# A change to a kernel

A Trainium2 kernel in raw Bass. Each change is traced through the code before it is run; then its result is given, and at the end why.

## The inputs

From the reference program:

~~~python
D_MODEL = 2048
BATCH = 1
SEQ = 512
DEPTH = 1
CHUNK = 64
Q_BLOCK = 128
N_HEADS = 16
Q_LORA = 512
KV_LORA = 512
QK_NOPE = 128
QK_ROPE = 64
V_HEAD = 128
MLA_WIDTH = N_HEADS * V_HEAD
ROPE_THETA = 10000.0
LRU_WIDTH = D_MODEL
LRU_BLOCKS = 16
LRU_BLOCK_DIM = LRU_WIDTH // LRU_BLOCKS
CONV_K = 4
LRU_C = 8.0
PLE_DIM = 256
EPS = 1e-6
IN_SIZES = (Q_LORA, KV_LORA, QK_ROPE, MLA_WIDTH, LRU_WIDTH, LRU_WIDTH, D_MODEL, D_MODEL)
IN_TOTAL = sum(IN_SIZES)
IN_SPLITS = tuple(int(s) for s in np.cumsum(IN_SIZES)[:-1])
kernel_name = "hybrid_mla_rglru_gated_merge"
_drawn_inputs = setup_inputs
def setup_inputs(seed: int = 0) -> dict:
    key = jax.random.key(seed)
    ks = jax.random.split(key, 32)
    f32 = jnp.float32
    def nrm(k, shape, fan_in):
        return jax.random.normal(k, shape, f32) * (fan_in ** -0.5)
    def gain(k, shape):
        return 1.0 + 0.02 * jax.random.normal(k, shape, f32)
    x = jax.random.normal(ks[0], (BATCH, SEQ, D_MODEL), f32)
    p = jax.random.normal(ks[1], (DEPTH, BATCH, SEQ, PLE_DIM), f32)
    offset = jax.random.randint(ks[2], (BATCH, 1), 0, 4096, dtype=jnp.int32)
    positions = offset + jnp.arange(SEQ, dtype=jnp.int32)[None, :]
    u = jax.random.uniform(ks[3], (DEPTH, LRU_WIDTH), f32, 0.9, 0.999)
    a0 = u ** (1.0 / LRU_C)
    lru_lambda = jnp.log(a0) - jnp.log1p(-a0)
    return {
        "x": x,
        "p": p,
        "positions": positions,
        "attn_norm": gain(ks[4], (DEPTH, D_MODEL)),
        "w_in": nrm(ks[5], (DEPTH, D_MODEL, IN_TOTAL), D_MODEL),
        "q_a_norm": gain(ks[6], (DEPTH, Q_LORA)),
        "w_q_b": nrm(ks[7], (DEPTH, Q_LORA, N_HEADS * (QK_NOPE + QK_ROPE)), Q_LORA),
        "kv_a_norm": gain(ks[8], (DEPTH, KV_LORA)),
        "w_kv_b": nrm(ks[9], (DEPTH, KV_LORA, N_HEADS * (QK_NOPE + V_HEAD)), KV_LORA),
        "conv_w": nrm(ks[10], (DEPTH, CONV_K, LRU_WIDTH), CONV_K),
        "conv_b": 0.01 * jax.random.normal(ks[11], (DEPTH, LRU_WIDTH), f32),
        "w_rg": nrm(ks[12], (DEPTH, LRU_BLOCKS, LRU_BLOCK_DIM, LRU_BLOCK_DIM), LRU_BLOCK_DIM),
        "b_rg": 0.01 * jax.random.normal(ks[13], (DEPTH, LRU_WIDTH), f32),
        "w_ig": nrm(ks[14], (DEPTH, LRU_BLOCKS, LRU_BLOCK_DIM, LRU_BLOCK_DIM), LRU_BLOCK_DIM),
        "b_ig": 0.01 * jax.random.normal(ks[15], (DEPTH, LRU_WIDTH), f32),
        "lru_lambda": lru_lambda,
        "w_o_mla": nrm(ks[16], (DEPTH, MLA_WIDTH, D_MODEL), MLA_WIDTH),
        "w_o_lru": nrm(ks[17], (DEPTH, LRU_WIDTH, D_MODEL), LRU_WIDTH),
        "w_out": nrm(ks[18], (DEPTH, D_MODEL, D_MODEL), D_MODEL),
        "ple_norm": gain(ks[19], (DEPTH, D_MODEL)),
        "w_ple_gate": nrm(ks[20], (DEPTH, D_MODEL, D_MODEL), D_MODEL),
        "w_ple": nrm(ks[21], (DEPTH, PLE_DIM, D_MODEL), PLE_DIM),
        "final_norm": gain(ks[22], (D_MODEL,)),
    }
def setup_inputs(seed=0):
    import zlib
    import numpy as np
    out = dict(_drawn_inputs(seed))
    spreads = {}
    factors = {'attn_norm': 8.0,
     'q_a_norm': 8.0,
     'kv_a_norm': 8.0,
     'conv_b': 15.438,
     'b_rg': 64.0,
     'b_ig': 64.0,
     'ple_norm': 64.0,
     'final_norm': 7.988,
     'p': 3.193,
     'w_ple_gate': 4.781,
     'w_ple': 3.193}
    for name, (base, spread) in spreads.items():
        noise = np.random.default_rng([zlib.crc32(name.encode()), seed]).standard_normal(out[name].shape)
        drawn = base * np.exp(spread * noise) if base else spread * noise
        out[name] = __import__('jax').numpy.asarray(drawn.astype(out[name].dtype))
    for name, factor in factors.items():
        out[name] = (out[name] * factor).astype(out[name].dtype)
    return out
~~~

## The kernel

This version passes the check below. Parts that the changes do not touch are left out, as marked.

~~~python
from contextlib import ExitStack
import numpy as np
import concourse.bass as bass
from concourse import mybir
F32 = mybir.dt.float32
F32R = mybir.dt.float32r
I32 = mybir.dt.int32
ALU = mybir.AluOpType
ACT = mybir.ActivationFunctionType
AX_X = mybir.AxisListType.X
P = 128
EPS = 1e-6
# ... lines 13 to 15 left out
QK_ROPE = 64
# ... lines 17 to 19 left out
class Chain:
    def __init__(self, eng, sem):
        self.eng, self.sem, self.n = eng, sem, 0
        self.i, self.stride, self.start = 0, 0, 0
    def __call__(self, ins, wait=True):
# ... lines 25 to 28 left out
    def enter(self, i, stride):
        self.i, self.stride, self.start = i, stride, self.n
    def leave(self, trips):
        assert self.n - self.start == self.stride, f"a body has {self.n - self.start} steps"
        self.n = self.start + self.stride * trips
        self.i, self.stride = 0, 0
def trunk_layer(nc, x, p, positions, vectors, conv_w, w_in, w_q_b, w_kv_b, w_rg, w_ig, w_o_mla, w_o_lru,
                w_out, w_ple_gate, w_ple, final_norm, rope_const, out):
    S, D = x.shape
# ... lines 38 to 40 left out
    TT = S // P
    KD = D // P
    KL = LORA // P
    KP = PLE // P
    W = 512
    NG = D // W
    RING = 4
    RAWC = 4
    SCALE = 1.0 / float(np.sqrt(QK_NOPE + QK_ROPE))
    assert S == W and TT == 4 and KD == 16 and KL == 4 and HEADS == 16 and NG == 4 and KP == 2
    COL_Q, COL_KV, COL_KR = 0, LORA, 2 * LORA
    COL_GMLA = COL_KR + QK_ROPE
    COL_U = COL_GMLA + D
    COL_GLRU = COL_U + D
# ... lines 55 to 62 stand in the diff
    C_QR = (C_M3 + 2 * RAWC, C_M3 + 4 * RAWC)
    C_ATT = C_M3 + KD + 2 * KL
    C_Y = C_ATT + NG * 3 * KL
    C_O = C_Y + 2 * NG * KD
# ... lines 67 to 81 stand in the diff
    V_CW = N1
    N2 = 4 * KD
    ple_scr = nc.dram_tensor("ple_scr", [NG, P, TT, W], F32).ap()
    sig_scr = nc.dram_tensor("sig_scr", [2 * NG, P, 4, S], F32).ap()
    gate_scr = nc.dram_tensor("gate_scr", [NG, P, 4, S], F32).ap()
    lru_scr = nc.dram_tensor("lru_scr", [NG, P, 4, S], F32).ap()
    o_scr = nc.dram_tensor("o_scr", [NG, P, 4, S], F32).ap()
    with ExitStack() as ctx:
        def sb(name, shape, dt=F32):
            return ctx.enter_context(nc.sbuf_tensor(name, shape, dt))
        def sem(name):
            return ctx.enter_context(nc.semaphore(name))
        def lay(*tensors):
# ... lines 95 to 100 stand in the diff
        stage = sb("stage", [P, 4, W])
        ident = sb("ident", [P, P])
        ones = sb("ones", [P, P])
# ... lines 104 to 116 left out
        R1, R2 = 2 * KD * S, 2 * KD * S
        hhi, hlo, xraw, sqj, praw, vrow, pthi, ptlo = lay(
            ("hhi", [P, KD, S], F32R), ("hlo", [P, KD, S], F32R),
# ... lines 120 to 125 stand in the diff
            ("xclo", [P, 4, S], F32R), ("rr", [P, 4, S], F32), ("ii", [P, 4, S], F32),
            ("gg", [P, 4, S], F32), ("sqa", [P, S], F32), ("lru_pad", [P, R2 - 4 * S - P - 25 * S], F32),
            ("graw", [P, KD, 2 * P], F32), ("gwhi", [P, 4, 2 * P], F32R), ("gwlo", [P, 4, 2 * P], F32R))
        (_, qlhi, qllo, kvhi, kvlo, cosT, sinT, latq, latkv, tsw, krz, tmp, krw, krw2, posi, _, krhi, krlo0, krlo1) = lay(
# ... lines 130 to 138 left out
        krlo = (krlo0, krlo1)
        (qnhi, qnlo, knhi, knlo, vhi, vlo, prob, pjhi, pjlo, _, _, qrf, qr) = lay(
            ("qnhi", [P, 4, S], F32R), ("qnlo", [P, 4, S], F32R),
            ("knhi", [P, 4, S], F32R), ("knlo", [P, 4, S], F32R),
            ("vhi", [P, TT, W], F32R), ("vlo", [P, TT, W], F32R),
            ("prob", [P, 10 * P], F32), ("pjhi", [P, 10 * P], F32R), ("pjlo", [P, 10 * P], F32R),
            ("att_pad", [P, R1 - 24 * S - 30 * P], F32), ("att_r2", [P, R2], F32),
# ... lines 146 to 149 left out
        x1, x1hi, mhi, mlo, x1lo = lay(
            ("x1", [P, TT, D], F32), ("x1hi", [P, KD, S], F32R),
            ("mhi", [P, KD, S], F32R), ("mlo", [P, KD, S], F32R), ("x1lo", [P, KD, S], F32R))
        _, plep, gfin = lay(("ple_r1", [P, R1], F32), ("plep", [P, NG, TT, W], F32), ("gfin", [P, D], F32))
        ps = ctx.enter_context(nc.psum_tensor("ps", [P, 8, 512], F32))
        raw_landed = [sem("raw_landed0"), sem("raw_landed1")]
# ... lines 156 to 161 stand in the diff
         pt_hi, pt_lo, vec_ready, stage_stored, sumsq_ready, root_asked, root_ready, xs_ready, h_hi,
         h_lo, sp_exp_asked, sp_exp_ready, sp_ready, gsig_ready, graw_landed, gw_hi, gw_lo, gates_done, xc_ready,
         xc_hi, xc_lo, ri_ready, decay_ready, var_ready, mult_ready, lgate_ready, lru_ready) = map(sem, (
            "hi_ready lo_ready chunk_used dve_step act_step consts_ready p_landed vec_landed turned "
            "pt_hi pt_lo vec_ready stage_stored sumsq_ready root_asked root_ready xs_ready h_hi "
# ... lines 167 to 186 stand in the diff
            return i * (i + 1) // 2 * P
        TURN = {0: (0, 0, 0), 1: (1, 0, 4 * P), 3: (1, 3 * P, 7 * P), 2: (2, 0, 8 * P)}
        TURN_BANKS = ((0, 0, 4 * P), (1, 4 * P, 4 * P), (2, 8 * P, 2 * P))
        qr_heads = qr[:].rearrange("q (u e) n -> q u e n", e=2)
        def head_rows(e):
            return slice(e * QK_ROPE, (e + 1) * QK_ROPE)
# ... lines 193 to 199 left out
        def _(sp):
            sp.dma_start(praw[:], p.rearrange("(t q) n -> q t n", q=P)).then_inc(p_landed, 16)
            def slot_free(r, i=0, stride=0):
                if r >= 2:
                    sp.wait_ge(lo_ready, i * (stride * RAWC) + (r - 1) * RAWC)
            def block_rows(w, col, j):
                return w[j * RAWC * P:(j + 1) * RAWC * P, bass.ds(col, W)].rearrange("(k q) n -> q k n", q=P)
            def load_x(t):
                sp.dma_start(xraw[:, t], x[t * P:(t + 1) * P, :]).then_inc(x_landed[t], 16)
# ... lines 209 to 216 left out
            def two_groups(c0, i, sources):
                for g, (w, col) in enumerate(sources):
                    for j in range(4):
# ... lines 220 to 229 stand in the diff
            two_groups(C_M2, 0, ((w_in, m2), (w_in, COL_Q)))
            two_groups(C_LAT + KD, 0, ((w_in, COL_KV),))
            wq = w_q_b.rearrange("(k q) (h d) -> q k h d", q=P, h=HEADS)
            wkv = w_kv_b.rearrange("(k q) (h d) -> q k h d", q=P, h=HEADS)
            for n, (what, j) in enumerate((("m", 0), ("m", 1), ("qr", 0), ("m", 2), ("qr", 1), ("m", 3))):
                r = C_M3 // RAWC + n
                slot_free(r)
                if what == "m":
                    sp.dma_start(raw[:, r % 2], block_rows(w_in, m2 + W, j)).then_inc(raw_landed[r % 2], 16)
# ... lines 239 to 252 left out
            sp.sem_inc(raw_landed[r % 2], 16 * (KL - 1))
# ... lines 254 to 259 left out
            for t in range(TT):
                sp.wait_ge(out_ready[t], 2)
                sp.dma_start(out[t * P:(t + 1) * P, :], x1[:, t]).then_inc(out_stored, 16)
            sp.wait_ge(out_stored, 16 * TT)
        @block.gpsimd
        def _(pool):
# ... lines 266 to 269 left out
            pool.wait_ge(consts_ready, 4)
            pool.affine_select(out=ident[:], in_=ident[:], compare_op=ALU.not_equal, fill=1.0, base=0,
# ... lines 272 to 282 stand in the diff
            def split(c, i=0, stride=0):
                if c >= C_END:
                    return
                if c % RAWC == 0:
                    act.wait_ge(raw_landed[c // RAWC % 2], landed(c, i, stride))
                if c >= RING:
                    act.wait_ge(chunk_used, i * stride + (c - RING + 1))
                act.activation(whi[:, c % RING], raw[:, c // RAWC % 2, c % RAWC], ACT.Copy).then_inc(hi_ready, 1)
# ... lines 291 to 294 left out
            for k in range(KP):
                act.activation(pthi[:, k], ps[:, k], ACT.Copy).then_inc(pt_hi, 1)
# ... lines 297 to 309 left out
            def ple_out(g):
                s = (g + 1) % 2
                act.wait_ge(chunk_used, (g + 1) * KP)
                for m in range(TT):
                    ins = act.activation(ple_stage(g)[:, m], ps[:, 4 * s + m], ACT.Copy)
# ... lines 315 to 327 left out
            act.wait_ge(x_rstd, 1)
# ... lines 329 to 337 left out
            split(C_M)
            x_turned(2)
            split(C_M + 1)
            x_turned(3)
# ... lines 342 to 372 stand in the diff
                    for t in range(4):
                        act.activation(upad[:, t, 3:], rr[:, t], ACT.Tanh,
                                       scale=sp8[:, bass.ds(i * 4 + t, 1)]).then_inc(decay_ready, 1)
                if k == 1:
                    act.wait_ge(decay_ready, i * 8 + 4)
                    for t in range(4):
                        act.activation(rr[:, t], rr[:, t], ACT.Exp,
                                       scale=nsp8[:, bass.ds(i * 4 + t, 1)]).then_inc(decay_ready, 1)
                if k == 4:
                    for t in range(4):
# ... lines 383 to 389 stand in the diff
                    act.wait_ge(lru_ready, i + 1)
                    act.dma_start(lru_scr[bass.ds(i, 1)].rearrange("a q m n -> q (a m) n"), gg[:]).then_inc(stage_stored, 16)
            def lru_input(i, n):
                for k in range(KD):
# ... lines 394 to 396 left out
                    if k == 8:
                        act.activation(gwhi[:], graw[:, bass.ds(i * 4 + 4 * n, 4)], ACT.Copy).then_inc(gw_hi, 1)
            def lru_gates(i, n):
                for k in range(KD):
                    split(C_LRU + n * 2 * KD + RING + KD + k, i, 2 * KD)
                    if k in (2, 4, 6, 7):
                        t = (2, 4, 6, 7).index(k)
                        act.wait_ge(xc_ready, i * 4 + (4 * n + t + 1))
                        act.activation(xchi[:, t], xc[:, t], ACT.Copy).then_inc(xc_hi, 1)
# ... lines 406 to 448 left out
            def merge_gate_out(n, s, used, stored):
                for m in range(4):
                    ins = act.activation(stage[:, m], ps[:, 4 * s + m], ACT.Sigmoid)
# ... lines 452 to 645 left out
        def _(dve):
            step = Chain(dve, dve_step)
            def signal(s, n=1):
                dve.sem_inc(s, n)
            def lo_of(out_, whole, hi):
                return dve.tensor_tensor(out_, whole, hi.bitcast(F32), ALU.subtract)
# ... lines 652 to 656 left out
            def mean_square(j, sums, t=slice(0, TT)):
                step(dve.tensor_scalar(nrm[:, j, 0, t], sums, 1.0 / D, EPS, ALU.mult, ALU.add))
                step(dve.reciprocal(nrm[:, j, 1, t], nrm[:, j, 0, t]))
                signal(root_asked)
# ... lines 661 to 668 stand in the diff
                lo_of(ptlo[:, k], ps[:, k], pthi[:, k]).then_inc(pt_lo, 1)
            dve.wait_ge(turned, 2)
            dve.wait_ge(pt_lo, KP)
# ... lines 672 to 675 left out
            def ple_out(g):
                s = (g + 1) % 2
                dve.wait_ge(chunk_used, (g + 1) * KP)
                for m in range(TT):
                    ins = dve.tensor_copy(ple_stage(g)[:, m], ps[:, 4 * s + m])
                ins.then_inc(released[s], 1)
# ... lines 682 to 692 left out
            for k in range(KD):
                s = X_SET[k // 4]
                dve.wait_ge(h_hi, k + 1)
                dve.scalar_tensor_tensor(hlo[:, k], ps[:, 4 * s + k % 4], vec[:, V_ATTN + k:V_ATTN + k + 1],
                                         hhi[:, k].bitcast(F32), ALU.mult, ALU.subtract).then_inc(h_lo, 1)
# ... lines 698 to 703 stand in the diff
            dve.wait_ge(sp_exp_ready, 1)
            step(dve.tensor_scalar(spt[:, 2], spt[:, 1], 2.0, None, ALU.add))
            step(dve.reciprocal(spt[:, 3], spt[:, 2]))
# ... lines 707 to 709 left out
            for odd in (17, 15, 13, 11, 9, 7, 5, 3):
                step(dve.scalar_tensor_tensor(spt[:, 3], spt[:, 3], 1.0 / odd, spt[:, 2], ALU.add, ALU.mult))
            step(dve.scalar_tensor_tensor(spt[:, 3], spt[:, 3], 1.0, spt[:, 1], ALU.add, ALU.mult))
            step(dve.tensor_scalar(spt[:, 0], lam, -1.0, 0.0, ALU.mult, ALU.max))
            step(dve.scalar_tensor_tensor(spt[:, 0], spt[:, 3], 2.0, spt[:, 0], ALU.mult, ALU.add))
# ... lines 715 to 729 stand in the diff
                dve.wait_ge(chunk_used, i * (2 * KD) + (C_LRU + KD))
                for m in range(4):
                    step(dve.tensor_copy(upad[:, m, 3:], ps[:, 4 + m]), wait=m == 3)
                signal(released[1])
                for m in range(4):
# ... lines 735 to 745 left out
                    if m % 2:
                        for t in (m - 1, m):
                            dve.wait_ge(xc_hi, i * 4 + (t + 1))
                            lo_of(xclo[:, t], xc[:, t], xchi[:, t]).then_inc(xc_lo, 1)
# ... lines 750 to 763 left out
                signal(released[0])
                for m in range(4):
# ... lines 766 to 772 stand in the diff
            TURN2 = float(np.round((2 * np.pi - TURN1) * 2.0 ** 22) / 2.0 ** 22)
            TURN3 = float(np.float32(2 * np.pi - TURN1 - TURN2))
# ... lines 775 to 784 left out
            lo_of(krw2[:, :, QK_ROPE:], krw[:], krw2[:, :, 0:QK_ROPE]).then_inc(krw_lo, 1)
# ... lines 786 to 789 left out
            def latent(c, bank0, lat, n):
                dve.wait_ge(chunk_used, c)
# ... lines 792 to 802 left out
            def normalised(lat, gain, asked, lo, hi, n):
# ... lines 804 to 807 left out
                for m in range(KL):
                    dve.scalar_tensor_tensor(lat[:, m], lat[:, m], vec[:, gain + m:gain + m + 1], tmp[:, 3],
                                             ALU.mult, ALU.mult).then_inc(lat_ready, 1)
                for m in range(KL):
                    dve.wait_ge(lat_hi, n + m + 1)
                    lo_of(lo[:, m], lat[:, m], hi[:, m]).then_inc(lat_lo, 1)
            def rotate(tiles, swapped_tiles, n):
# ... lines 815 to 821 left out
                for tile, other in zip(tiles, swapped_tiles):
                    step(dve.tensor_tensor(tile, tile, other, ALU.add), wait=tile is tiles[-1])
# ... lines 824 to 827 left out
            step(dve.tensor_tensor(tmp[:, 4], krz[:], tsw[:], ALU.add))
            signal(kr_summed)
# ... lines 830 to 835 stand in the diff
            latent(C_LAT + 2 * KD, 4, latkv, KL)
            variance(4, 2)
            signal(released[1])
# ... lines 839 to 843 left out
            with dve.Fori(0, NG // 2) as i:
# ... lines 845 to 849 left out
                def projection_lo(b, part):
                    hi, lo = ((qnhi, qnlo), (knhi, knlo), (vhi, vlo))[part]
                    s = (part + b + 1) % 2
                    for m in range(4):
                        dve.wait_ge(proj_hi, i * 24 + (12 * b + 4 * part + m + 1))
# ... lines 855 to 859 left out
                for b in range(2):
# ... lines 861 to 871 left out
                    def normalise(h, *tiles):
                        dve.wait_ge(exp_done, i * 32 + (16 * b + 4 * h + (3 - tiles[-1]) + 1))
                        at = slice(min(tiles), max(tiles) + 1)
# ... lines 875 to 963 left out
            for g in range(NG):
                dve.wait_ge(chunk_used, C_O + (g + 1) * KD)
                for t in range(TT):
                    at = x1[:, t, g * W:(g + 1) * W]
# ... lines 968 to 979 left out
            def join(g, t):
                dve.wait_ge(egate_ready, TT * g + t + 1)
                at = x1[:, t, g * W:(g + 1) * W]
# ... lines 983 to 995 left out
            for n in range(2):
                two = slice(2 * n, 2 * n + 2)
# ... lines 998 to 1005 left out
                for t in (2 * n, 2 * n + 1):
                    dve.tensor_scalar(x1[:, t, 0:(NG - 1) * W], x1[:, t, 0:(NG - 1) * W], nrm[:, 2, 3, t:t + 1], None,
                                      ALU.mult).then_inc(out_ready[t], 1)
                    at = x1[:, t, (NG - 1) * W:]
# ... lines 1010 to 1014 left out
        def _(pe):
            def mm(o, l, r, start, stop):
                return pe.matmul(o, l, r, start=start, stop=stop)
            def features(s, slot, ahi, alo, first, last):
                for m in range(4):
# ... lines 1020 to 1023 left out
                    ins = mm(o, l, ahi, False, last)
                return ins
            def tokens(s, slot, ahi, alo, first, last):
                for m in range(4):
# ... lines 1028 to 1031 left out
                    ins = mm(o, l, whi[:, slot], False, last)
                return ins
            def claim(s, n, i=0, per=0):
                if n:
                    pe.wait_ge(released[s], i * per + n)
            def chunk(c, what, s, ahi, alo, k, kn, i=0, stride=0):
                pe.wait_ge(lo_ready, i * stride + (c + 1))
                what(s, c % RING, ahi, alo, k == 0, k == kn - 1).then_inc(chunk_used, 1)
            use = [0, 0]
            def take(s):
                claim(s, use[s])
# ... lines 1043 to 1049 stand in the diff
                    ins = pe.transpose(ps[:, k, t * P:(t + 1) * P], praw[:, t, k * P:(k + 1) * P], ident[:])
            ins.then_inc(turned, 1)
            pe.wait_ge(vec_landed, 48)
# ... lines 1053 to 1059 left out
            def turn_x(n):
                take(X_SET[n])
                for k in range(4 * n, 4 * n + 4):
                    for t in range(TT):
                        ins = pe.transpose(ps[:, 4 * X_SET[n] + k % 4, t * P:(t + 1) * P], xraw[:, t, k * P:(k + 1) * P], ident[:])
                    ins.then_inc(turned, 1)
# ... lines 1066 to 1068 left out
            pe.wait_ge(xs_ready, 3)
            turn_x(0)
            turn_x(1)
# ... lines 1072 to 1086 stand in the diff
                    for j in range(2):
                        o = ps[:, 4 + 2 * (t % 2) + j]
# ... lines 1089 to 1091 left out
                        ins = mm(o, l, xchi[:, t], False, True)
                    ins.then_inc(gates_done, 1)
# ... lines 1094 to 1097 left out
                for k in range(KD):
                    chunk(C_LRU + KD + k, features, 0, hhi[:, k], hlo[:, k], k, KD, i, 2 * KD)
                    if k in (7, 10):
                        first = 0 if k == 7 else 2
# ... lines 1102 to 1105 left out
            def square_sum(bank, n):
                pe.wait_ge(sq_ready, n)
                ins = mm(ps[:, bank], ones[:], stage[:, 0], True, True)
# ... lines 1109 to 1116 left out
            for k in range(KD):
                chunk(C_LAT + KD + k, features, 1, hhi[:, k], hlo[:, k], k, KD)
                if k == 6:
# ... lines 1120 to 1122 left out
                    for j in range(KD):
                        mm(ps[:, 1], krw2[:, j], hhi[:, j], j == 0, False)
                        ins = mm(ps[:, 1], krw2[:, j], hlo[:, j], False, j == KD - 1)
# ... lines 1126 to 1143 left out
            with pe.Fori(0, NG // 2) as i:
# ... lines 1145 to 1151 left out
                for b in range(2):
# ... lines 1153 to 1158 left out
                    pe.wait_ge(lat_lo, 2 * KL)
                    for k in range(KL):
                        chunk(c + KL + k, features, ks, kvhi[:, k], kvlo[:, k], k, KL, i, 24)
                    take(pt)
                    for k in range(KL):
# ... lines 1164 to 1169 stand in the diff
                        if h:
                            pe.wait_ge(exp_done, i * 32 + (n - 3))
                        keys = (q + 1) * P
                        o = ps[:, 4 * ks + q, 0:keys]
                        at = slice(q * P, (q + 1) * P)
# ... lines 1175 to 1179 left out
                        mm(o, qr[:, h, at], krlo[h % 2][:, 0:keys], False, True).then_inc(s_done, 1)
                    def turn(h, q):
                        n = 16 * b + 4 * h + (3 - q)
                        pe.wait_ge(p_ready, i * 32 + (n + 1))
                        for j in range(q + 1):
                            bank, at, _ = TURN[j]
                            at += (q - j) * P
                            o = score_at(q) + j * P
                            ins = pe.transpose(ps[:, 4 * pt + bank, at:at + P], prob[:, o:o + P], ident[:])
                        ins.then_inc(t_done, 1)
                    def values(h):
# ... lines 1191 to 1193 left out
                        at = slice(h * P, (h + 1) * P)
                        for j in range(TT):
# ... lines 1196 to 1199 left out
                            ins = mm(o, vlo[:, j, at], pjhi[:, r], False, j == TT - 1)
# ... lines 1201 to 1231 left out
            def turn_x1(g):
# ... lines 1233 to 1235 left out
                for kk in range(4):
                    k = 4 * g + kk
                    for t in range(TT):
                        ins = pe.transpose(ps[:, 4 * ((g + 1) % 2) + kk, t * P:(t + 1) * P], x1[:, t, k * P:(k + 1) * P], ident[:])
                    ins.then_inc(x1t_done, 1)
            for part, (c0, hi, lo, done) in enumerate(((C_O, mhi, mlo, m_split), (C_E, x1hi, x1lo, x1_lo))):
                for g in range(NG):
                    claim((g + 1) % 2, use[(g + 1) % 2])
                    use[(g + 1) % 2] += 1
                    last = part and g == NG - 1
# ... lines 1246 to 1288 left out
~~~

## The check

Each version is built for the chip and then run in the instruction-level simulator with its race detector on. The run must end, and the outputs must be finite and agree with the reference within bounds. A version can fail by a data race, a semaphore race, a deadlock, NaN or inf, wrong values, a read of memory that it has not written, or a refusal by the build. The simulator fills memory that was never written with NaN and refuses most reads of bytes that still belong to an earlier tile.

## Change 1, to the kernel above

~~~diff
--- before.py
+++ after.py
@@ -55,8 +55,7 @@
     COL_M = COL_GLRU + D
     C_PLE = 0
     C_M = C_PLE + NG * KP
-    C_G = C_M + 2 * (NG - 1) * KD
-    C_LRU = C_G + NG * KD
+    C_LRU = C_M + 2 * KD
     C_M2 = C_LRU + 2 * NG * KD
     C_LAT = C_M2 + KD
     C_M3 = C_LAT + 2 * KD
@@ -67,15 +66,18 @@
     C_E = C_O + NG * KD
     C_END = C_E + NG * KD
     U_M = (5, 4)
-    U_G = (8, 7)
-    U_LRU = (10, 9)
-    U_M2 = 21
-    U_LAT = (14, 22)
-    U_M3 = 16
-    U_QR = 24
-    U_ATT = (17, 26)
-    U_Y = (27, 36)
-    U_O = (31, 40)
+    U_SEVEN = (6, 5)
+    U_LRU = (14, 13)
+    U_M2 = 25
+    U_LAT = (18, 26)
+    U_M3 = 20
+    U_QR = 28
+    U_ATT = (21, 30)
+    U_Y = (31, 40)
+    U_O = (35, 44)
+    UNITS, BATCHES = 4 * NG, 16 * NG
+    H = S // 2
+    LAG = 4
     V_ATTN, V_PLE, V_CB, V_BRG, V_BIG, V_LAM = (KD * n for n in range(6))
     V_QA, V_KVA = 6 * KD, 6 * KD + KL
     N1 = 6 * KD + 2 * KL
@@ -95,6 +97,10 @@
             with ExitStack() as place:
                 return [place.enter_context(nc.sbuf_tensor(n, s, d)) for n, s, d in tensors]
         sb("line_pad", [P, 96])
+        with ExitStack() as place:
+            wblock = [place.enter_context(nc.sbuf_tensor(f"wblock{n}", [P, 4, 2 * P], F32)) for n in range(3)]
+            tw1 = place.enter_context(nc.sbuf_tensor("tw1", [P, 4, 2, P], F32))
+            cut2 = place.enter_context(nc.sbuf_tensor("cut2", [P, 2, 7, 2, P], F32R))
         raw = sb("raw", [P, 2, RAWC, W])
         whi = sb("whi", [P, RING, W], F32R)
         wlo = sb("wlo", [P, RING, W], F32R)
@@ -120,6 +126,12 @@
             ("xraw", [P, TT, D], F32), ("sqj", [P, TT, D], F32),
             ("praw", [P, TT, PLE], F32), ("vrow", [P, 2, P], F32),
             ("pthi", [P, KP, S], F32R), ("ptlo", [P, KP, S], F32R))
+        _, shi, slo, cut0, cut1, tw0, _ = lay(
+            ("seven_r1", [P, R1], F32),
+            ("shi", [P, 4, KD // 2, H], F32R), ("slo", [P, 4, KD // 2, H], F32R),
+            ("cut0", [P, 2, 7, 2, P], F32R), ("cut1", [P, 2, 7, 2, P], F32R), ("tw0", [P, 4, 2, P], F32),
+            ("seven_pad", [P, 8], F32))
+        _, swhole, _ = lay(("seven_r12", [P, R1 + R2], F32), ("swhole", [P, 4, KD // 2, H], F32), ("whole_pad", [P, 8], F32))
         _, upad, _, xc, xchi, xclo, rr, ii, gg, sqa, _, graw, gwhi, gwlo = lay(
             ("lru_r1", [P, R1], F32),
             ("upad", [P, 4, S + 3], F32), ("upad_pad", [P, P - 16], F32), ("xc", [P, 4, S], F32), ("xchi", [P, 4, S], F32R),
@@ -156,6 +168,7 @@
         o_landed = [sem(f"o_landed{n}") for n in range(NG)]
         swapped = [sem(f"swapped{n}") for n in range(3)]
         out_ready = [sem(f"out_ready{n}") for n in range(TT)]
+        block_landed = [sem(f"block_landed{n}") for n in range(3)]
         x_landed = [sem(f"x_landed{n}") for n in range(TT)]
         released = [sem("released0"), sem("released1")]
         (hi_ready, lo_ready, chunk_used, dve_step, act_step, consts_ready, p_landed, vec_landed, turned,
@@ -167,20 +180,30 @@
             "h_lo sp_exp_asked sp_exp_ready sp_ready gsig_ready graw_landed gw_hi gw_lo gates_done xc_ready "
             "xc_hi xc_lo ri_ready decay_ready var_ready mult_ready lgate_ready lru_ready").split())
         (krw_landed, krw_hi, krw_lo, pos_landed, angle_ready, sin_ready, sq_ready, sum_done, kr_done,
-         lat_ready, lat_hi, lat_lo, x_rstd, kr_ready, kr_hi, kr_lo, kr_zero, sig_stored, stage_idle, gate_landed, proj_hi, qr_hi,
+         lat_ready, lat_hi, lat_lo, x_rstd, kr_ready, kr_hi, kr_lo, kr_zero, sig_stored, stage_idle, s_whole, s_hi, s_lo, cut_whi, sums_ready, cut_thi, cut_lo, cut_lo_part, cut_used,
+         z_ready, z_gate, z_done, z_stored, gate_landed, proj_hi, qr_hi,
          qr_lo, s_done, nb_ready, exp_done, p_ready, t_done, pj_hi, pj_lo, pv_done, o_out, o_split,
          l_split, sig_landed, y_out, m_split, xr_landed, x1_ready, x1t_done, x1_hi, x1_lo, ple_landed,
          rstd1_ready, egate_ready, x2_ready, l_landed, rotated, out_stored, rope_raw,
          lat_raw, lat_square, halves_swapped, kr_summed, last_done, square_ready,
          rstd2_ready) = map(sem, (
             "krw_landed krw_hi krw_lo pos_landed angle_ready sin_ready sq_ready sum_done kr_done "
-            "lat_ready lat_hi lat_lo x_rstd kr_ready kr_hi kr_lo kr_zero sig_stored stage_idle gate_landed proj_hi qr_hi "
+            "lat_ready lat_hi lat_lo x_rstd kr_ready kr_hi kr_lo kr_zero sig_stored stage_idle s_whole s_hi s_lo cut_whi sums_ready cut_thi cut_lo cut_lo_part cut_used "
+            "z_ready z_gate z_done z_stored gate_landed proj_hi qr_hi "
             "qr_lo s_done nb_ready exp_done p_ready t_done pj_hi pj_lo pv_done o_out o_split "
             "l_split sig_landed y_out m_split xr_landed x1_ready x1t_done x1_hi x1_lo ple_landed "
             "rstd1_ready egate_ready x2_ready l_landed rotated out_stored rope_raw "
             "lat_raw lat_square halves_swapped kr_summed last_done square_ready rstd2_ready").split())
         block = ctx.enter_context(nc.Block())
         X_SET = (0, 1, 0, 1)
+        cuts, tws = (cut1, cut2, cut0), (tw0, tw1)
+        z = stage[:].rearrange("q m (e n) -> q (m e) n", e=2)
+        W11, W21, W22, T1, T3, T2, T4 = range(7)
+        PRODUCTS = (W11, W21, T2, T3, T1, T4, W22)
+        def quarters(n):
+            return wblock[n % 3][:].rearrange("q (k e) (f n) -> q (e f) k n", e=2, f=2)
+        def unit_group(u):
+            return (sig_scr, u // 2 + 2) if u < UNITS // 2 else (gate_scr, u // 2 - NG)
         def ple_stage(g):
             return stage[:] if g == 0 else sqj[:, g - 1].rearrange("q (m n) -> q m n", n=W)
         def score_at(i):
@@ -220,10 +243,17 @@
                         r = c0 // RAWC + 4 * g + j
                         slot_free(r, i, 8)
                         sp.dma_start(raw[:, r % 2], block_rows(w, col, j)).then_inc(raw_landed[r % 2], 16)
-            with sp.Fori(0, NG - 1) as i:
-                two_groups(C_M, i, ((w_in, i * (2 * W) + COL_M), (w_in, i * (2 * W) + (COL_M + W))))
-            with sp.Fori(0, NG // 2) as i:
-                two_groups(C_G, i, ((w_in, i * (2 * W) + COL_GMLA), (w_in, i * (2 * W) + (COL_GMLA + W))))
+            two_groups(C_M, 0, ((w_in, COL_M), (w_in, COL_M + W)))
+            for n in range(BATCHES):
+                u, j = n // 4, n % 4
+                col = COL_M + 2 * W + 2 * P * u if u < UNITS // 2 else COL_GMLA + 2 * P * (u - UNITS // 2)
+                if n < 3:
+                    sp.wait_ge(lo_ready, C_LRU - RAWC if n < 2 else C_LRU)
+                else:
+                    sp.wait_ge(cut_lo, n - 2)
+                sp.dma_start(wblock[n % 3][:], w_in[4 * j * P:4 * (j + 1) * P, col:col + 2 * P].rearrange(
+                    "(k q) n -> q k n", q=P)).then_inc(block_landed[n % 3], 16)
+            sp.wait_ge(cut_lo, BATCHES)
             with sp.Fori(0, NG) as i:
                 two_groups(C_LRU, i, ((w_in, i * W + COL_U), (w_in, i * W + COL_GLRU)))
             m2 = COL_M + 2 * (NG - 1) * W
@@ -272,11 +302,14 @@
                                pattern=[[-1, P]], channel_multiplier=1).then_inc(consts_ready, 1)
             pool.memset(maskl[0:1, 0:CHUNK].bitcast(F32), 1.0).then_inc(consts_ready, 1)
             pool.memset(maskr[0:1, CHUNK:P].bitcast(F32), NEG).then_inc(consts_ready, 1)
-            with pool.Fori(0, C_END // (2 * RAWC)) as i:
+            def low_parts(c0, i):
                 for k in range(2 * RAWC):
-                    pool.wait_ge(hi_ready, i * (2 * RAWC) + (k + 1))
+                    pool.wait_ge(hi_ready, i * (2 * RAWC) + (c0 + k + 1))
                     pool.tensor_tensor(wlo[:, k % RING], raw[:, k // RAWC, k % RAWC],
                                        whi[:, k % RING].bitcast(F32), ALU.subtract).then_inc(lo_ready, 1)
+            low_parts(C_PLE, 0)
+            with pool.Fori(0, (C_END - C_LRU) // (2 * RAWC)) as i:
+                low_parts(C_LRU, i)
         @block.scalar
         def _(act):
             step = Chain(act, act_step)
@@ -342,31 +375,63 @@
             split(C_M + 2)
             ple_out(3)
             split(C_M + 3)
+            for g in range(2):
+                s = (g + 1) % 2
+                for k in range(KD):
+                    if g == 0 or k < KD - RING:
+                        split(C_M + RING + g * KD + k)
+                    n = g * KD + k - LAG
+                    if n >= 0 and n % 2 == 0 and n < 16:
+                        at = (slice(None), n // 4, slice(4 * (n // 2 % 2), 4 * (n // 2 % 2) + 4))
+                        act.wait_ge(s_whole, n // 2 + 1)
+                        act.activation(shi[at], swhole[at], ACT.Copy).then_inc(s_hi, 1)
+                act.wait_ge(chunk_used, C_M + (g + 1) * KD)
+                act.wait_ge(stage_stored, 16 * (NG + g))
+                for m in range(4):
+                    ins = act.activation(stage[:, m], ps[:, 4 * s + m], ACT.Sigmoid)
+                ins.then_inc(released[s], 1)
+                act.wait_ge(released[s], U_M[s] + 1)
+                act.dma_start(sig_scr[g], stage[:]).then_inc(stage_stored, 16)
+            def sigmoid_unit(u):
+                act.wait_ge(z_ready, u + 1)
+                gate = u >= UNITS // 2
+                act.activation(z[:, 4:8] if gate else z[:, 0:4], z[:, 0:4], ACT.Sigmoid).then_inc(z_gate, 1)
+            def store_unit(u):
+                if u >= UNITS // 2:
+                    act.wait_ge(z_done, u - UNITS // 2 + 1)
+                else:
+                    act.wait_ge(z_gate, u + 1)
+                scr, g = unit_group(u)
+                act.dma_start(scr[g][:, 2 * (u % 2):2 * (u % 2) + 2], stage[:, 0:2]).then_inc(z_stored, 16)
+            for n in range(BATCHES + 10):
+                if n < BATCHES:
+                    cut = cuts[n % 3]
+                    if n < 3:
+                        act.wait_ge(s_hi, 8)
+                        act.wait_ge(s_lo, 16)
+                    if n == 1:
+                        act.wait_ge(chunk_used, C_LRU)
+                    if n >= 3:
+                        act.wait_ge(cut_used, n - 2)
+                    act.wait_ge(block_landed[n % 3], 16 * (n // 3 + 1))
+                    act.activation(cut[:, 0, W11:W21 + 1], quarters(n)[:, 0::2], ACT.Copy).then_inc(cut_whi, 1)
+                    act.activation(cut[:, 0, W22], quarters(n)[:, 3], ACT.Copy).then_inc(cut_whi, 1)
+                    act.wait_ge(sums_ready, n + 1)
+                    act.activation(cut[:, 0, T1:], tws[n % 2][:], ACT.Copy).then_inc(cut_thi, 1)
+                u, j = n // 4 - 1, n % 4
+                if u >= 0 and j == 2 and u < UNITS:
+                    sigmoid_unit(u)
+                u, j = n // 4 - 2, n % 4
+                if u >= 0 and j == 0 and u < UNITS:
+                    store_unit(u)
+            act.wait_ge(cut_used, BATCHES)
             for j, w in enumerate((w_rg, w_ig)):
                 act.dma_start(graw[:, :, j * P:(j + 1) * P], w.rearrange("h i j -> i h j")).then_inc(graw_landed, 16)
+            for c in range(C_LRU, C_LRU + RING):
+                split(c)
             act.wait_ge(sp_exp_asked, 1)
             act.activation(spt[:, 1], spt[:, 0], ACT.Exp, scale=-1.0).then_inc(sp_exp_ready, 1)
-            with act.Fori(0, NG - 1) as i:
-                for g in range(2):
-                    s = (g + 1) % 2
-                    for k in range(KD):
-                        split(C_M + RING + g * KD + k, i, 2 * KD)
-                    act.wait_ge(stage_stored, i * 32 + 16 * (NG + g))
-                    for m in range(4):
-                        ins = act.activation(stage[:, m], ps[:, 4 * s + m], ACT.Sigmoid)
-                    ins.then_inc(released[s], 1)
-                    act.wait_ge(released[s], i + (U_M[s] + 1))
-                    act.dma_start(sig_scr[bass.ds(i * 2 + g, 1)].rearrange("a q m n -> q (a m) n"), stage[:]).then_inc(stage_stored, 16)
-            with act.Fori(0, NG // 2) as i:
-                for g in range(2):
-                    s = (g + 1) % 2
-                    for k in range(KD):
-                        split(C_G + RING + g * KD + k, i, 2 * KD)
-                    act.wait_ge(stage_stored, i * 32 + 16 * (NG + 2 * (NG - 1) + g))
-                    for m in range(4):
-                        act.activation(stage[:, m], ps[:, 4 * s + m], ACT.Sigmoid).then_inc(gsig_ready, 1)
-                    act.wait_ge(released[s], i + (U_G[s] + 1))
-                    act.dma_start(gate_scr[bass.ds(i * 2 + g, 1)].rearrange("a q m n -> q (a m) n"), stage[:]).then_inc(stage_stored, 16)
+            act.wait_ge(z_stored, 16 * UNITS)
             def lru_finish(k, i):
                 if k == 0:
                     act.wait_ge(ri_ready, i * 8 + 8)
@@ -383,7 +448,7 @@
                         act.wait_ge(var_ready, i * 4 + (t + 1))
                         act.activation(upad[:, t, 3:], upad[:, t, 3:], ACT.Sqrt).then_inc(mult_ready, 1)
                 if k == 6:
-                    act.wait_ge(stage_stored, i * 16 + 16 * (4 * NG - 2))
+                    act.wait_ge(stage_stored, i * 16 + 16 * (NG + 2))
                     for m in range(4):
                         act.activation(gg[:, m], ps[:, m], ACT.Sigmoid).then_inc(lgate_ready, 1)
                 if k == 12:
@@ -661,8 +726,6 @@
             def token_rstd(j, asked, t=slice(0, TT)):
                 dve.wait_ge(root_ready, asked)
                 newton(nrm[:, j, 2, t], nrm[:, j, 0, t], nrm[:, j, 3, t])
-            for e in range(2):
-                dve.memset(krlo[e][head_rows(1 - e)].bitcast(F32), 0.0).then_inc(kr_zero, 1)
             dve.wait_ge(turned, 1)
             for k in range(KP):
                 dve.wait_ge(pt_hi, k + 1)
@@ -698,6 +761,96 @@
                 if k % 4 == 3:
                     dve.wait_ge(h_lo, k + 1)
                     signal(released[s])
+            def chunk_lo(c):
+                dve.wait_ge(hi_ready, c + 1)
+                dve.tensor_tensor(wlo[:, c % RING], raw[:, c // RAWC % 2, c % RAWC],
+                                  whi[:, c % RING].bitcast(F32), ALU.subtract).then_inc(lo_ready, 1)
+            def sum_piece(f, p):
+                k = slice(4 * p, 4 * p + 4, 2)
+                k2 = slice(4 * p + 1, 4 * p + 4, 2)
+                at = swhole[:, :, 2 * p:2 * p + 2]
+                one, two = slice(0, H), slice(H, S)
+                first, second = (two, two) if f == 0 else (one, two)
+                def part(t, kk, tok):
+                    return t[:, kk, tok].bitcast(F32)
+                if f % 2 == 0:
+                    ka, kb = (k, k2) if f == 0 else (k, k)
+                    step(dve.tensor_tensor(at[:, f], part(hhi, ka, first), part(hhi, kb, second), ALU.subtract))
+                    step(dve.tensor_tensor(at[:, f], at[:, f], part(hlo, ka, first), ALU.add))
+                    step(dve.tensor_tensor(at[:, f], at[:, f], part(hlo, kb, second), ALU.subtract))
+                else:
+                    kk, op = (k, ALU.subtract) if f == 1 else (k2, ALU.add)
+                    step(dve.tensor_tensor(at[:, f], at[:, f - 1 if f == 1 else 1], part(hhi, kk, one), op))
+                    step(dve.tensor_tensor(at[:, f], at[:, f], part(hlo, kk, one), op))
+                if p % 2:
+                    signal(s_whole)
+            def sum_low(n):
+                dve.wait_ge(s_hi, n // 2 + 1)
+                at = (slice(None), n // 4, slice(2 * (n % 4), 2 * (n % 4) + 2))
+                lo_of(slo[at], swhole[at], shi[at]).then_inc(s_lo, 1)
+            dve.wait_ge(stage_stored, 16 * NG)
+            for c in range(2 * KD):
+                chunk_lo(C_M + c)
+                if 3 <= c < 19:
+                    sum_piece((c - 3) // 4, (c - 3) % 4)
+                elif 19 <= c < 27:
+                    sum_low(2 * (c - 19))
+                    sum_low(2 * (c - 19) + 1)
+            def sum_step(n, k):
+                tw, w = tws[n % 2], quarters(n)
+                if k == 0:
+                    dve.wait_ge(block_landed[n % 3], 16 * (n // 3 + 1))
+                    if n == 1:
+                        dve.wait_ge(lo_ready, C_LRU)
+                    if n >= 2:
+                        dve.wait_ge(cut_lo, n - 1)
+                    step(dve.tensor_tensor(tw[:, 0:2], w[:, 0::3], w[:, 1:2].broadcast_to([P, 2, 2, P]), ALU.add))
+                elif k == 1:
+                    step(dve.tensor_tensor(tw[:, 2], tw[:, 1], w[:, 0], ALU.add))
+                else:
+                    step(dve.tensor_tensor(tw[:, 3], tw[:, 2], w[:, 2], ALU.add))
+                    signal(sums_ready)
+            def low_step(n, k):
+                cut, w = cuts[n % 3], quarters(n)
+                if k == 0:
+                    dve.wait_ge(cut_whi, 2 * n + 1)
+                    lo_of(cut[:, 1, W11:W21 + 1], w[:, 0::2], cut[:, 0, W11:W21 + 1]).then_inc(cut_lo_part, 1)
+                elif k == 1:
+                    dve.wait_ge(cut_whi, 2 * n + 2)
+                    lo_of(cut[:, 1, W22], w[:, 3], cut[:, 0, W22]).then_inc(cut_lo_part, 1)
+                else:
+                    dve.wait_ge(cut_thi, n + 1)
+                    dve.wait_ge(cut_lo_part, 2 * n + 2)
+                    lo_of(cut[:, 1, T1:], tws[n % 2][:], cut[:, 0, T1:]).then_inc(cut_lo, 1)
+            def combine(u):
+                s = (u + 1) % 2
+                q = ps[:, 4 * s:4 * s + 4].rearrange("q b (e n) -> q (b e) n", e=2)
+                dve.wait_ge(cut_used, 4 * (u + 1))
+                if u:
+                    dve.wait_ge(z_stored, 16 * u)
+                step(dve.tensor_copy(z[:, 7], q[:, 0]))
+                step(dve.tensor_tensor(z[:, 0:6:5], q[:, 1:3], z[:, 7:8].broadcast_to([P, 2, H]), ALU.add))
+                step(dve.tensor_tensor(z[:, 4], z[:, 5], q[:, 3], ALU.add))
+                step(dve.tensor_tensor(z[:, 3:7:3], q[:, 4:5].broadcast_to([P, 2, H]), z[:, 4:6], ALU.subtract))
+                step(dve.tensor_tensor(z[:, 1:3], z[:, 4:7:2], q[:, 5:7], ALU.add))
+                signal(released[s])
+                signal(z_ready)
+            def gate_unit(u):
+                dve.wait_ge(z_gate, u + 1)
+                step(dve.tensor_tensor(z[:, 0:4], z[:, 0:4], z[:, 4:8], ALU.mult))
+                signal(z_done)
+            for n in range(BATCHES + 10):
+                for k in range(3):
+                    if 0 < n <= BATCHES:
+                        low_step(n - 1, k)
+                    if n < BATCHES:
+                        sum_step(n, k)
+                u, j = n // 4 - 1, n % 4
+                if 0 <= u < UNITS and j == 2:
+                    combine(u)
+                u, j = n // 4 - 2, n % 4
+                if UNITS // 2 <= u < UNITS and j == 0:
+                    gate_unit(u)
             lam = vec[:, V_LAM:V_LAM + KD]
             step(dve.scalar_tensor_tensor(spt[:, 0], lam, -1.0, lam, ALU.mult, ALU.max))
             signal(sp_exp_asked)
@@ -715,15 +868,6 @@
             step(dve.tensor_scalar(sp8[:], spt[:, 0], LRU_C, None, ALU.mult))
             step(dve.tensor_scalar(nsp8[:], spt[:, 0], -LRU_C, None, ALU.mult))
             signal(sp_ready)
-            with dve.Fori(0, NG // 2) as i:
-                step.enter(i, 8)
-                for g in range(2):
-                    s = (g + 1) % 2
-                    for m in range(4):
-                        dve.wait_ge(gsig_ready, i * 8 + (4 * g + m + 1))
-                        step(dve.tensor_tensor(stage[:, m], ps[:, 4 * s + m], stage[:, m], ALU.mult))
-                    signal(released[s])
-            step.leave(NG // 2)
             step(dve.memset(upad[:, :, 0:3], 0.0))
             with dve.Fori(0, NG) as i:
                 step.enter(i, 49)
@@ -766,7 +910,7 @@
                     step(dve.tensor_tensor(gg[:, m], gg[:, m], xc[:, m], ALU.mult), wait=m == 3)
                 signal(lru_ready)
             step.leave(NG)
-            dve.wait_ge(stage_stored, 16 * (5 * NG - 2))
+            dve.wait_ge(stage_stored, 16 * (2 * NG + 2))
             dve.wait_ge(pos_landed, 16)
             MAGIC = 1.5 * 2.0 ** 23
             TURN1 = 6.28125
@@ -830,6 +974,8 @@
             rotate([tmp[:, 4]], [tsw[:]], 0)
             signal(kr_ready)
             dve.wait_ge(kr_hi, 1)
+            for e in range(2):
+                dve.memset(krlo[e][head_rows(1 - e)].bitcast(F32), 0.0).then_inc(kr_zero, 1)
             for e in range(2):
                 rows = head_rows(e)
                 lo_of(krlo[e][rows], tmp[rows, 4], krhi[rows]).then_inc(kr_lo, 1)
@@ -1043,7 +1189,6 @@
                 use[s] += 1
             take(0)
             pe.wait_ge(consts_ready, 7)
-            pe.wait_ge(kr_zero, 2)
             pe.wait_ge(p_landed, 16)
             for k in range(KP):
                 for t in range(TT):
@@ -1072,15 +1217,37 @@
             turn_x(2)
             turn_x(3)
             ple(3)
-            for c0, u0, pairs in ((C_M, U_M, NG - 1), (C_G, U_G, NG // 2)):
-                with pe.Fori(0, pairs) as i:
-                    for g in range(2):
-                        s = (g + 1) % 2
-                        claim(s, u0[s], i, 1)
-                        for k in range(KD):
-                            if g == 0 and c0 == C_M:
-                                pe.wait_ge(h_lo, k + 1)
-                            chunk(c0 + g * KD + k, features, s, hhi[:, k], hlo[:, k], k, KD, i, 2 * KD)
+            for g in range(2):
+                s = (g + 1) % 2
+                claim(s, U_M[s])
+                for k in range(KD):
+                    if g == 0:
+                        pe.wait_ge(h_lo, k + 1)
+                    chunk(C_M + g * KD + k, features, s, hhi[:, k], hlo[:, k], k, KD)
+            def moving(i, k):
+                one, two = slice(0, H), slice(H, S)
+                if i in (0, 1, 5):
+                    at = (slice(None), 2 * k + (i > 0), two if i == 5 else one)
+                    return hhi[at], hlo[at]
+                at = (slice(None), {4: 0, 2: 1, 3: 2, 6: 3}[i], k)
+                return shi[at], slo[at]
+            for n in range(BATCHES):
+                u, j = n // 4, n % 4
+                s = (u + 1) % 2
+                if j == 0:
+                    claim(s, U_SEVEN[s] + u // 2)
+                pe.wait_ge(cut_lo, n + 1)
+                for e in range(2):
+                    k = 2 * j + e
+                    for i, what in enumerate(PRODUCTS):
+                        o = ps[:, 4 * s + i // 2, i % 2 * H:(i % 2 + 1) * H]
+                        h, l = cuts[n % 3][:, 0, what, e], cuts[n % 3][:, 1, what, e]
+                        ahi, alo = moving(i, k)
+                        last = k == KD // 2 - 1
+                        pe.matmul(o, h, ahi, start=k == 0 and i % 2 == 0, stop=False, skip_group_check=True)
+                        pe.matmul(o, h, alo, start=False, stop=False, skip_group_check=True)
+                        ins = pe.matmul(o, l, ahi, start=False, stop=last, skip_group_check=True)
+                ins.then_inc(cut_used, 1)
             with pe.Fori(0, NG) as i:
                 def gates(t):
                     pe.wait_ge(xc_lo, i * 4 + (t + 1))
@@ -1164,6 +1331,7 @@
                         chunk(c + 2 * KL + k, tokens, pt, kvhi[:, k], kvlo[:, k], k, KL, i, 24)
                     take(ks)
                     pe.wait_ge(kr_lo, 2)
+                    pe.wait_ge(kr_zero, 2)
                     pe.wait_ge(qr_lo, i * 2 + (b + 1))
                     def scores(h, q):
                         n = 16 * b + 4 * h + (3 - q)
~~~

### Trace

1. The hunks in order.
- Constants: `C_LRU = C_M + 2 * KD` = 40 (was 168). `U_SEVEN = (6, 5)`, and later U values rise by 4. UNITS = 16, BATCHES = 64.
- Layout: wblock0..2, tw1 and cut2 sit on the bytes of raw/whi/wlo. shi, slo, cut0, cut1, tw0 and swhole sit in R2 and past it.
- New semaphores and the helpers `quarters`, `z` (a view of `stage`) and `unit_group`.
- SP: one pair of C_M groups, then 64 block loads.
- Pool: low parts only for chunks 0..7 and from 40 on.
- ACT: two sigmoid groups through `stage`, then cut copies, sigmoids and stores. The `stage_stored` constants change.
- DVE: `chunk_lo`, sums, lows, `combine`, `gate_unit`. The krlo memset moves later.
- PE: seven products per unit into 4 banks. The `kr_zero` wait moves.

2. Space. wblock takes 3 × 4096 B, tw1 4096 B and cut2 14336 B: 30720 B under the 32768 B of raw, whi and wlo. Past R2, cut0 + cut1 + tw0 + pad is 3584 + 3584 + 1024 + 8 = 8200 floats. x1lo already reaches 8192 floats there, so growth is at most 32 B.

3. Is the algebra right? `quarters` gives w0=A11, w1=A21, w2=A12, w3=A22 (feature half, chunk parity). The stride of e (256) is twice that of f (128), so `(e f)` merges. Sums: tw0=A11+A21, tw1=A21+A22, tw2=tw1+A11, tw3=tw2+A12. Moving sums: s0=B12-B22, s1=s0-B11, s2=B11-B12, s3=s1+B21.
- z0 = q0+q1 = C11.
- z4 = A11B12-A11B22-(A21+A22)B22, and adding q5 gives C12.
- z3 = q4-z4 = C22.
- z2 = q4-z5+q6 = C21.

All four match, and `cut` slots W11, W21, W22, T1, T3, T2, T4 agree with tw order.

4. PSUM bits. Each bank holds two products, with `start=k == 0 and i % 2 == 0`. The even product clears the whole bank's bits before the odd one first writes, and the odd one then overwrites where bits are clear, which the Trainium skill's PSUM page states. Each `combine` instruction has one PSUM input.

5. lo_ready now has two writers. Pool reaches 8. DVE starts after `dve.wait_ge(stage_stored, 16 * NG)`, whose PLE stores need chunk_used 8, hence lo_ready 8. Pool resumes at hi_ready 41, after ACT's `wait_ge(cut_used, BATCHES)`. The increments are ordered. Raw parity holds: 40 // 4 = 10 is even, as 42 was.

6. Deadlock in the C_M phase? ACT waits s_whole n/2+1 after issuing split relative n+8. DVE signals it at relative chunk n+4, already split. At n=14, s_whole 8 comes at relative 18 while ACT has split 22. sum_low at relative 26 needs s_hi 8, which ACT gives at t=18. No cycle.

7. Overlays. swhole covers praw and pthi; their last PE reads precede the PLE outputs covered by stage_stored 64. cut1, cut2 and cut0 are first written after `wait_ge(s_hi, 8)` and `wait_ge(s_lo, 16)`. cut2 (n=1) also waits chunk_used 40. wblock0 and wblock1 lie in raw[0], whose last chunks are 32..35, and SP waits lo_ready 36. wblock2 waits 40. tw1 waits `lo_ready, C_LRU`. Each closes.

8. Batch ring. SP for n=3 waits cut_lo 1, batch 0 finished; n=63 waits 61, batch 60. The increment follows cut_lo_part, cut_thi and thus sums_ready, so both engines' reads of wblock are done. ACT reuses a cut at n after cut_used n-2. sum_step(n) reuses tw after cut_lo n-1. PE waits cut_lo n+1. Middle trip n=30: DVE low(29), sum(30), then `combine(6)` with cut_used 28, reachable because lows through 29 exist.

9. Set claims: unit 0 waits released[1] ≥ 5, unit 1 released[0] ≥ 6, unit 2 released[1] ≥ 6 from combine(0), unit 15 released[0] ≥ 13. Then U_LRU = (14, 13) follows from eight more uses each.

10. Who owns `stage` when `combine(0)` writes it? ACT's second group does `act.dma_start(sig_scr[g], stage[:]).then_inc(stage_stored, 16)`, taking stage_stored from 80 to 96. That DMA reads all of `stage`. ACT had waited for 64 and 80 before its own writes, so only the last store is open.
DVE's `combine(0)` waits `cut_used, 4`, and its store wait is under `if u:`, absent for u = 0. It then writes `z[:, 7]`, the second half of stage[:, 3].

11. Could another chain carry the 96? cut_used 4 comes from PE, whose waits are cut_lo and released. released[0] = 6 is counted by the activation before the DMA is issued. ACT in the batch loop waits s_hi, s_lo, chunk_used, cut_used, block_landed and sums_ready, none raised by that store. SP waits lo_ready and cut_lo. The first printed wait for 96 is in `lru_finish` at k == 6, `i * 16 + 16 * (NG + 2)`, long after. z_stored is raised only by stores that ACT issues after `combine(0)`. The DMA page says completion is known only from the full semaphore, so the DMA's read of `stage` is unordered with DVE's write. Time makes an actual overlap unlikely, but nothing orders it.

12. Later units: combine(1) waits z_stored 16, and gate units wait z_gate and z_done. ACT stores unit u at n=4u+8, before combine(u+1) at 4u+10. After the loop ACT waits cut_used 64 before graw and splits, and z_stored 256 before the LRU. DVE's `16 * (2 * NG + 2)` = 160 equals 96 + 64. The kr_zero wait on PE precedes the first scores. Later hidden users of stage are not printed.

13. Weighing: values, space and the wait cycle hold. One unordered pair remains, the last sig_scr[1] store reading `stage` against combine(0) writing it, present on every schedule as a missing order. The forecast is a data race report at combine(0). The doubt is whether the detector judges order or only overlap.

Verdict before the run: it fails with a data race (chance of passing: 17 in 100).

### Result

The version failed with a data race.

~~~text
RaceCondition: Single-core race (core 0)
WRITE(stage) without proper synchronization with prior op READ(stage) that updates stage_stored to 96, but this WRITE only waited on stage_stored >= 80. The prior op is SDMA packets on HWDGE queue of Activation (qActDynamicHW) engines 0,1,2,3,4,5,6,7,8,9,10,11,12,13,14,15 (#8 on engine 0).
Prior Instruction I-941 : ACT DMACopy wait:S[released0]>=6 out=[dt.float32@sig_scr_set+262144:[[2048, 128], [1, 2048]]] in=[dt.float32@stage_set:[[2048, 128], [1, 2048]]] queue=qActDynamicHW mode=Copy oob_is_err=True cce_op=AluOpType.bypass single_packet=False ant_dge_precooked=True  update:S[stage_stored]+=16
Current Instruction I-3558 : DVE TensorCopy wait:S[cut_used]>=4 out=[dt.float32@stage_set+1792:[[2048, 128], [1, 256]]] in=[dt.float32@ps_set+2048:[[4096, 128], [1, 256]]]  update:S[dve_step]++1
~~~

## Trying a fix

Steps 10 and 11 found it: I-3558 is the `z[:, 7]` copy of `combine(0)`, waiting on `cut_used` 4, and I-941 is the `sig_scr[1]` store, raising `stage_stored` to 96. Unit 0 has to wait for 96, since its `if u:` skips the only store wait.

~~~diff
--- before.py
+++ after.py
@@ -829,4 +829,6 @@
                 if u:
                     dve.wait_ge(z_stored, 16 * u)
+                else:
+                    dve.wait_ge(stage_stored, 16 * (NG + 2))
                 step(dve.tensor_copy(z[:, 7], q[:, 0]))
                 step(dve.tensor_tensor(z[:, 0:6:5], q[:, 1:3], z[:, 7:8].broadcast_to([P, 2, H]), ALU.add))
~~~

The new wait is for 16 * 6 = 96, the full count after the second sigmoid store, and precedes every `stage` write of unit 0. ACT issues that store before its batch loop, so no cycle arises. The next `stage_stored` increment follows ACT's wait for `z_stored` 256, hence `combine(0)`. Later units keep their `z_stored` chain. The remaining risk is a second fault in the overlays or in left-out lines, hidden by the first; it looks modest. Chance of passing: 83 in 100.

The patched version passed the check.

The run confirms that waiting for 96 in `combine(0)` cures the fault and that no second one was hidden behind it in the simulator; the patched version was not run on a chip. It adds only the missing order, for unit 0 alone, and gives up no part of the change. An ACT wait for 96 before its batch loop would also serve, through `cut_whi`, `cut_lo` and `cut_used`, but would hold back the cut copies too.

## Why change 1 failed

The deciding rule is in the Trainium skill's DMA page: only the full semaphore increment tells that a DMA is finished.

In the kernel before the change, DVE's gate loop wrote `stage` only after `gsig_ready`, which ACT raised after its own `stage_stored` wait. The change removed that loop and its chain.

The hazard is real, but four batches lie between issue and write, so actual corruption on a chip is unclear and not run.

The trace in hindsight. The forecast was right. Step 10 decided it, and step 11 found no other chain to 96. One detail of step 4 is false: seven products lie in four banks, so the fourth bank holds only one, not two. This changes nothing in its argument. Step 11's list of ACT waits leaves out `z_ready`, `z_gate` and `z_done`, but none of them is raised before `combine(0)` writes, so the finding stands. The result settles the doubt of step 13: the detector judges order, not overlap in time. The patched version supports the closings of steps 3 to 9 in the simulator. The remark in step 11 that an overlap is unlikely is an estimate that no run shows. Step 12 left later hidden users of `stage` open; the patched version's pass shows no fault there in the simulator.

To carry over. When a change gives a staging buffer a new first writer, check that its first write is ordered after every earlier DMA that reads the bytes, for example by its own wait for the full count or through a chain from another engine's wait, especially where the loop's store wait stands under `if u:`.
